# Order of the q and v projections inside the delta-rule group loop, and the ring depth of the token-major v tiles

A Trainium2 kernel in Tile, reviewed for correctness before it was run.

## The reference

~~~python
import math
import jax, jax.numpy as jnp
from jax import lax
import numpy as np
D_MODEL = 1024
BATCH = 1
SEQ = 1024
DEPTH = 2
N_MIXERS = 2
N_GDN_LAYERS = (DEPTH + 1) // 2
N_SSD_LAYERS = DEPTH // 2
CONV_K = 4
EPS = 1e-6
GDN_H_QK = 8
GDN_H_V = 16
GDN_DK = 128
GDN_DV = 128
GDN_QK_W = GDN_H_QK * GDN_DK
GDN_V_W = GDN_H_V * GDN_DV
GDN_CONV_C = 2 * GDN_QK_W + GDN_V_W
GDN_IN_W = GDN_CONV_C + GDN_V_W + 2 * GDN_H_V
GDN_CHUNK = 64
SSD_D_INNER = 2 * D_MODEL
SSD_HEADDIM = 64
SSD_H = SSD_D_INNER // SSD_HEADDIM
SSD_N = 128
SSD_G = 8
SSD_R = SSD_H // SSD_G
SSD_CONV_C = SSD_D_INNER + 2 * SSD_G * SSD_N
SSD_IN_W = SSD_D_INNER + SSD_CONV_C + SSD_H
SSD_CHUNK = 128
kernel_name = "hybrid_gdn_mamba2_interleaved"
def _rmsnorm(x, w):
    xf = x.astype(jnp.float32)
    y = xf * lax.rsqrt(jnp.mean(xf * xf, axis=-1, keepdims=True) + EPS)
    return (y * w.astype(jnp.float32)).astype(x.dtype)
def _l2norm(x):
    xf = x.astype(jnp.float32)
    return xf * lax.rsqrt(jnp.sum(xf * xf, axis=-1, keepdims=True) + EPS)
def _causal_conv(x, w):
    k = w.shape[0]
    c = x.shape[-1]
    return lax.conv_general_dilated(
        x, w[:, None, :].astype(x.dtype), (1,), [(k - 1, 0)],
        dimension_numbers=("NWC", "WIO", "NWC"), feature_group_count=c)
def _chunk_gated_delta_rule(q, k, v, g, beta):
    b, t, h, dk = q.shape
    dv = v.shape[-1]
    c = GDN_CHUNK
    n = t // c
    f32 = jnp.float32
    def blk(a):
        return a.astype(f32).reshape(b, n, c, h, a.shape[-1]).transpose(0, 3, 1, 2, 4)
    q, k, v = blk(q), blk(k), blk(v)
    g = g.astype(f32).reshape(b, n, c, h).transpose(0, 3, 1, 2)
    beta = beta.astype(f32).reshape(b, n, c, h).transpose(0, 3, 1, 2)
    gc = jnp.cumsum(g, axis=-1)
    tril = jnp.tril(jnp.ones((c, c), dtype=bool))
    strict = jnp.tril(jnp.ones((c, c), dtype=bool), k=-1)
    L = jnp.exp(jnp.where(tril, gc[..., :, None] - gc[..., None, :], -jnp.inf))
    kb = k * beta[..., None]
    vb = v * beta[..., None]
    kkt = jnp.einsum("bhncd,bhnsd->bhncs", kb, k) * L
    a_mat = jnp.where(strict, kkt, 0.0) + jnp.eye(c, dtype=f32)
    rhs = jnp.concatenate([vb, kb * jnp.exp(gc)[..., None]], axis=-1)
    sol = lax.linalg.triangular_solve(a_mat, rhs, left_side=True, lower=True,
                                      unit_diagonal=True)
    u, w = sol[..., :dv], sol[..., dv:]
    attn = jnp.einsum("bhncd,bhnsd->bhncs", q, k) * L
    q_dec = q * jnp.exp(gc)[..., None]
    k_dec = k * jnp.exp(gc[..., -1:] - gc)[..., None]
    g_last = jnp.exp(gc[..., -1])
    def step(S, inp):
        qd, kd, u_c, w_c, a_c, gl = inp
        v_new = u_c - jnp.einsum("bhcd,bhde->bhce", w_c, S)
        o = jnp.einsum("bhcd,bhde->bhce", qd, S) + jnp.einsum("bhcs,bhse->bhce", a_c, v_new)
        S = S * gl[..., None, None] + jnp.einsum("bhcd,bhce->bhde", kd, v_new)
        return S, o
    mv = lambda a: jnp.moveaxis(a, 2, 0)
    S0 = jnp.zeros((b, h, dk, dv), f32)
    _, o = lax.scan(step, S0, (mv(q_dec), mv(k_dec), mv(u), mv(w), mv(attn), mv(g_last)))
    return o.transpose(1, 0, 3, 2, 4).reshape(b, t, h, dv)
def _gated_deltanet(hid, w_in, conv_w, a_log, dt_bias, norm_w, w_out):
    b, t, _ = hid.shape
    proj = hid @ w_in
    qkv, z, b_raw, a_raw = jnp.split(
        proj, [GDN_CONV_C, GDN_CONV_C + GDN_V_W, GDN_CONV_C + GDN_V_W + GDN_H_V], axis=-1)
    qkv = jax.nn.silu(_causal_conv(qkv, conv_w))
    q, k, v = jnp.split(qkv, [GDN_QK_W, 2 * GDN_QK_W], axis=-1)
    rep = GDN_H_V // GDN_H_QK
    q = jnp.repeat(_l2norm(q.reshape(b, t, GDN_H_QK, GDN_DK)) * (GDN_DK ** -0.5), rep, axis=2)
    k = jnp.repeat(_l2norm(k.reshape(b, t, GDN_H_QK, GDN_DK)), rep, axis=2)
    v = v.reshape(b, t, GDN_H_V, GDN_DV)
    beta = jax.nn.sigmoid(b_raw.astype(jnp.float32))
    g = -jnp.exp(a_log.astype(jnp.float32)) * jax.nn.softplus(
        a_raw.astype(jnp.float32) + dt_bias.astype(jnp.float32))
    o = _chunk_gated_delta_rule(q, k, v, g, beta).astype(hid.dtype)
    o = _rmsnorm(o, norm_w) * jax.nn.silu(z.reshape(b, t, GDN_H_V, GDN_DV))
    return o.reshape(b, t, GDN_V_W) @ w_out
def _ssd_chunked(X, adt, Bm, Cm):
    b, t, h, p = X.shape
    q = SSD_CHUNK
    n = t // q
    f32 = jnp.float32
    X = X.astype(f32).reshape(b, n, q, SSD_G, SSD_R, p)
    adt = adt.astype(f32).reshape(b, n, q, SSD_G, SSD_R).transpose(0, 3, 4, 1, 2)
    Bm = Bm.astype(f32).reshape(b, n, q, SSD_G, SSD_N)
    Cm = Cm.astype(f32).reshape(b, n, q, SSD_G, SSD_N)
    acs = jnp.cumsum(adt, axis=-1)
    tril = jnp.tril(jnp.ones((q, q), dtype=bool))
    Lm = jnp.exp(jnp.where(tril, acs[..., :, None] - acs[..., None, :], -jnp.inf))
    cb = jnp.einsum("bnlgd,bnsgd->bgnls", Cm, Bm)
    y_diag = jnp.einsum("bgrnls,bnsgrp->bnlgrp", cb[:, :, None] * Lm, X)
    decay_states = jnp.exp(acs[..., -1:] - acs)
    states = jnp.einsum("bnsgd,bgrns,bnsgrp->bngrpd", Bm, decay_states, X)
    chunk_decay = jnp.exp(acs[..., -1])
    def step(S, inp):
        st, dec = inp
        return S * dec[..., None, None] + st, S
    S0 = jnp.zeros((b, SSD_G, SSD_R, p, SSD_N), f32)
    _, prev = lax.scan(step, S0, (jnp.moveaxis(states, 1, 0), jnp.moveaxis(chunk_decay, 3, 0)))
    prev = jnp.moveaxis(prev, 0, 1)
    y_off = jnp.einsum("bnlgd,bngrpd,bgrnl->bnlgrp", Cm, prev, jnp.exp(acs))
    return (y_diag + y_off).reshape(b, t, h, p)
def _mamba2(hid, w_in, conv_w, conv_b, dt_bias, a_log, d_skip, norm_w, w_out):
    b, t, _ = hid.shape
    proj = hid @ w_in
    z, xbc, dt = jnp.split(proj, [SSD_D_INNER, SSD_D_INNER + SSD_CONV_C], axis=-1)
    xbc = jax.nn.silu(_causal_conv(xbc, conv_w) + conv_b)
    xs, Bm, Cm = jnp.split(xbc, [SSD_D_INNER, SSD_D_INNER + SSD_G * SSD_N], axis=-1)
    xs = xs.reshape(b, t, SSD_H, SSD_HEADDIM)
    Bm = Bm.reshape(b, t, SSD_G, SSD_N)
    Cm = Cm.reshape(b, t, SSD_G, SSD_N)
    dt = jax.nn.softplus(dt.astype(jnp.float32) + dt_bias.astype(jnp.float32))
    A = -jnp.exp(a_log.astype(jnp.float32))
    y = _ssd_chunked(xs.astype(jnp.float32) * dt[..., None], A * dt, Bm, Cm)
    y = (y + xs.astype(jnp.float32) * d_skip.astype(jnp.float32)[:, None]).astype(hid.dtype)
    y = y.reshape(b, t, SSD_D_INNER) * jax.nn.silu(z)
    gs = SSD_D_INNER // SSD_G
    y = _rmsnorm(y.reshape(b, t, SSD_G, gs), norm_w.reshape(SSD_G, gs)).reshape(b, t, SSD_D_INNER)
    return y @ w_out
def _dt_bias_init(key, n):
    dt = jnp.exp(jax.random.uniform(key, (n,), minval=math.log(1e-3), maxval=math.log(1e-1)))
    return dt + jnp.log(-jnp.expm1(-dt))
def setup_inputs(seed: int = 0) -> dict:
    key = jax.random.key(seed)
    ks = jax.random.split(key, 20)
    nA, nB = N_GDN_LAYERS, N_SSD_LAYERS
    nrm = jax.random.normal
    return {
        "x": nrm(ks[0], (BATCH, SEQ, D_MODEL), jnp.float32),
        "norm_w": 1.0 + 0.01 * nrm(ks[1], (DEPTH, D_MODEL), jnp.float32),
        "gdn_w_in": nrm(ks[2], (nA, D_MODEL, GDN_IN_W), jnp.float32) * D_MODEL ** -0.5,
        "gdn_conv_w": nrm(ks[3], (nA, CONV_K, GDN_CONV_C), jnp.float32) * 0.5,
        "gdn_a_log": jnp.log(jax.random.uniform(ks[4], (nA, GDN_H_V), minval=1.0, maxval=16.0)),
        "gdn_dt_bias": jnp.stack([_dt_bias_init(kk, GDN_H_V) for kk in jax.random.split(ks[5], nA)]),
        "gdn_norm_w": 1.0 + 0.01 * nrm(ks[6], (nA, GDN_DV), jnp.float32),
        "gdn_w_out": nrm(ks[7], (nA, GDN_V_W, D_MODEL), jnp.float32) * GDN_V_W ** -0.5,
        "ssd_w_in": nrm(ks[8], (nB, D_MODEL, SSD_IN_W), jnp.float32) * D_MODEL ** -0.5,
        "ssd_conv_w": nrm(ks[9], (nB, CONV_K, SSD_CONV_C), jnp.float32) * 0.5,
        "ssd_conv_b": 0.01 * nrm(ks[10], (nB, SSD_CONV_C), jnp.float32),
        "ssd_dt_bias": jnp.stack([_dt_bias_init(kk, SSD_H) for kk in jax.random.split(ks[11], nB)]),
        "ssd_a_log": jnp.log(jax.random.uniform(ks[12], (nB, SSD_H), minval=1.0, maxval=16.0)),
        "ssd_d": 1.0 + 0.01 * nrm(ks[13], (nB, SSD_H), jnp.float32),
        "ssd_norm_w": 1.0 + 0.01 * nrm(ks[14], (nB, SSD_D_INNER), jnp.float32),
        "ssd_w_out": nrm(ks[15], (nB, SSD_D_INNER, D_MODEL), jnp.float32) * SSD_D_INNER ** -0.5,
        "final_norm_w": 1.0 + 0.01 * nrm(ks[16], (D_MODEL,), jnp.float32),
    }
def reference(x, norm_w, gdn_w_in, gdn_conv_w, gdn_a_log, gdn_dt_bias, gdn_norm_w, gdn_w_out,
              ssd_w_in, ssd_conv_w, ssd_conv_b, ssd_dt_bias, ssd_a_log, ssd_d, ssd_norm_w,
              ssd_w_out, final_norm_w):
    for i in range(DEPTH):
        hid = _rmsnorm(x, norm_w[i])
        j = i // N_MIXERS
        if i % N_MIXERS == 0:
            x = x + _gated_deltanet(hid, gdn_w_in[j], gdn_conv_w[j], gdn_a_log[j],
                                    gdn_dt_bias[j], gdn_norm_w[j], gdn_w_out[j])
        else:
            x = x + _mamba2(hid, ssd_w_in[j], ssd_conv_w[j], ssd_conv_b[j], ssd_dt_bias[j],
                            ssd_a_log[j], ssd_d[j], ssd_norm_w[j], ssd_w_out[j])
    return _rmsnorm(x, final_norm_w)
_first_inputs = setup_inputs
def setup_inputs(seed=0):
    import zlib
    import numpy as np
    out = dict(_first_inputs(seed))
    spreads = {}
    factors = {'norm_w': 3.785,
     'gdn_norm_w': 35.527,
     'ssd_conv_b': 49.768,
     'ssd_d': 64.0,
     'ssd_norm_w': 64.0,
     'final_norm_w': 32.838}
    for name, (base, spread) in spreads.items():
        noise = np.random.default_rng([zlib.crc32(name.encode()), seed]).standard_normal(out[name].shape)
        drawn = base * np.exp(spread * noise) if base else spread * noise
        out[name] = __import__('jax').numpy.asarray(drawn.astype(out[name].dtype))
    for name, factor in factors.items():
        out[name] = (out[name] * factor).astype(out[name].dtype)
    return out
_narrow_inputs = setup_inputs
def setup_inputs(seed=0):
    out = dict(_narrow_inputs(seed))
    wider = {'gdn_norm_w': 4.41, 'ssd_d': 12.0, 'ssd_norm_w': 10.82, 'final_norm_w': 6.45}
    for name, times in wider.items():
        mean = out[name].mean()
        out[name] = (mean + times * (out[name] - mean)).astype(out[name].dtype)
    return out
_drawn_inputs = setup_inputs
def setup_inputs(seed=0):
    import zlib
    import numpy as np
    out = dict(_drawn_inputs(seed))
    spreads = {}
    factors = {}
    for name, (base, spread) in spreads.items():
        noise = np.random.default_rng([zlib.crc32(name.encode()), seed]).standard_normal(out[name].shape)
        drawn = base * np.exp(spread * noise) if base else spread * noise
        out[name] = __import__('jax').numpy.asarray(drawn.astype(out[name].dtype))
    for name, factor in factors.items():
        out[name] = (out[name] * factor).astype(out[name].dtype)
    return out
~~~

## The kernel before

This version deadlocked:

~~~text
DeadlockException: Deadlock detected!
Tile gcrow_4101 (needed by I-4102, InstDMACopy from kernel.py::276) is waiting for a slot of tag 'gcr' of pool 'gw' (bufs=4); all of that tag's slots are held by gcrow_3247, gcrow_3252, gcrow_4055, gcrow_4060.
Tile lt_4089 (needed by I-4090, InstActivation from kernel.py::366) is waiting for a slot of tag 'LP' of pool 'gw' (bufs=4); all of that tag's slots are held by lt_4077, lt_4080, lt_4083, lt_4086.
Tile wr_4161 (needed by I-4162, InstDMACopy from kernel.py::183) is waiting for a slot of tag 'wr' (without tag= or offset=, a tile's tag is its name) of pool 'wring' (bufs=3); all of that tag's slots are held by wr_3447, wr_3759, wr_3765.
Tile wh_3449 (needed by I-3451, InstTensorCopy from kernel.py::70) is waiting for a slot of tag 'wh' (without tag= or offset=, a tile's tag is its name) of pool 'wring' (bufs=3); all of that tag's slots are held by wh_3143, wh_3149, wh_3443.
Tile qT_2851 (needed by I-3047, InstTensorScalarPtr from kernel.py::156) is waiting for a slot of tag 'qT' (without tag= or offset=, a tile's tag is its name) of pool 'gw' (bufs=3); all of that tag's slots are held by qT_1513, qT_1514, qT_2850.
Tile lt_3403 (needed by I-3404, InstActivation from kernel.py::546) is waiting for a slot of tag 'LS' of pool 'gw' (bufs=1); all of that tag's slots are held by lt_3264.
If the tiles on a line above must be live at the same time, raise bufs= for their tag or give some of them another tag.
[cut]
~~~

Parts that the change does not touch are left out, as marked.

~~~python
from contextlib import ExitStack, nullcontext
import concourse.bass as bass
import concourse.tile as tile
from concourse import mybir
from concourse._compat import with_exitstack
from concourse.masks import make_identity
F32 = mybir.dt.float32
F32R = mybir.dt.float32r
AF = mybir.ActivationFunctionType
ALU = mybir.AluOpType
AX = mybir.AxisListType
PSUM = bass.MemoryType.PSUM
EPS = 1e-6
P = 128
T = 1024
D = 1024
NT = T // P
KT = D // P
@with_exitstack
def hybrid_trunk(
    ctx: ExitStack,
    tc: tile.TileContext,
# ... lines 23 to 25 left out
):
# ... lines 27 to 30 left out
    const = ctx.enter_context(tc.tile_pool(name="const", bufs=1))
    apool = ctx.enter_context(tc.tile_pool(name="apool", bufs=2))
    wring = ctx.enter_context(tc.tile_pool(name="wring", bufs=3))
    cv = ctx.enter_context(tc.tile_pool(name="cv", bufs=2))
    st = ctx.enter_context(tc.tile_pool(name="st", bufs=3))
    psum = ctx.enter_context(tc.tile_pool(name="psum", bufs=2, space=PSUM))
    def ps(tag, bufs):
        return psum.tile([P, 512], F32, tag=tag, name=f"ps_{tag}", bufs=bufs)
# ... lines 39 to 42 left out
    ident = const.tile([P, P], F32, tag="ident", name="ident")
    make_identity(nc, ident)
    ones = const.tile([P, P], F32, tag="ones", name="ones")
    nc.gpsimd.memset(ones, 1.0)
    tri = const.tile([P, P], F32, tag="tri", name="tri")
    nc.gpsimd.affine_select(out=tri, in_=ones, pattern=[[1, P]], compare_op=ALU.is_ge,
                            fill=0.0, base=0, channel_multiplier=-1)
    expo = const.tile([P, 16], F32, tag="expo", name="expo")
# ... lines 51 to 55 left out
    def load_t(rows, tag):
        n = sum(r.shape[0] for r in rows)
        stage = cv.tile([P, 512], F32, tag="acc", name=f"stage_{tag}", bufs=3)
# ... lines 59 to 64 left out
        dst = const.tile([P, n], F32, tag=tag, name=tag)
# ... lines 66 to 71 left out
    def load_nw(pool, row):
        t = pool.tile([P, D], F32, tag="nw", name="nw", bufs=1)
        nc.sync.dma_start(t, row.partition_broadcast(P))
        return t
    def rms_rows(pool, xrow, nw):
        xn = pool.tile([P, D], F32, tag="xn", name="xn")
        ss = st.tile([P, 1], F32, tag="ss", name="ss")
        nc.scalar.activation(xn, xrow, AF.Square, accum_out=ss)
        r = st.tile([P, 1], F32, tag="rr", name="rr")
# ... lines 81 to 84 left out
    def rms_first(pool, xrow):
        xn = pool.tile([P, D], F32, tag="xn", name="xn")
        ss = st.tile([P, 2], F32, tag="ss2", name="ss2")
# ... lines 88 to 91 left out
    def rms_second(xrow, xn, ss, nw, emit):
        nc.scalar.activation(xn[:, 512:1024], xrow[:, 512:1024], AF.Square, accum_out=ss[:, 1:2])
        r = st.tile([P, 1], F32, tag="rr", name="rr")
# ... lines 95 to 101 left out
    def hid_tiles(pool):
        hid = {}
        tg = {"h": ("a0", "a1"), "l": ("a2", "a3")}
        for hl in "hl":
            for kh in range(2):
                for th in range(2):
                    hid[hl, kh, th] = pool.tile([P, 4, 512], F32R, tag=tg[hl][kh],
# ... lines 109 to 117 left out
    def load_w(w_in, col0, nco):
        res = []
        for kh in range(2):
            raw = wring.tile([P, 4, P], F32, tag="wr", name="wr", bufs=3)
            nc.sync.dma_start(raw[:, :, 0:nco],
                              w_in[kh * 512:(kh + 1) * 512, col0:col0 + nco].rearrange("(k p) c -> p k c", p=P))
            hi = wring.tile([P, 4, P], F32R, tag="wh", name="wh")
            lo = wring.tile([P, 4, P], F32R, tag="wl", name="wl")
# ... lines 126 to 152 left out
    def silu2(dst, src):
        th = cv.tile([P, 512], F32, tag="th", name="th")
        nc.scalar.activation(th, src, AF.Tanh, scale=0.5)
        nc.vector.scalar_tensor_tensor(out=dst, in0=th, scalar=1.0, in1=src, op0=ALU.add, op1=ALU.mult)
    def conv_halves(w_in, col0, hid, cw, ti, bias, emit):
        raws = []
        def consume(th, pt):
            raw = cv.tile([P, 515], F32, tag="raw", name="raw", bufs=3)
# ... lines 161 to 166 left out
            acc = cv.tile([P, 512], F32, tag="acc", name="acc", bufs=3)
# ... lines 168 to 177 left out
    def load_zw(pool, w_in, col0, tags, bufs):
        zh = pool.tile([P, KT, 256], F32R, tag=tags[0], name="zh", bufs=bufs)
        zl = pool.tile([P, KT, 256], F32R, tag=tags[1], name="zl", bufs=bufs)
        for k2 in range(4):
            raw = wring.tile([P, 2, 256], F32, tag="wr", name="wr", bufs=3)
# ... lines 183 to 185 left out
    def z_chunk(pool, hid, zw, n, z=None):
# ... lines 187 to 195 left out
        tz = pool.tile([P, 256], F32, tag="tz", name="tz", bufs=1)
        if z is None:
            z = pool.tile([P, 256], F32, tag="z", name="z", bufs=2)
# ... lines 199 to 215 left out
    def gates(pool, tmp, w_in, col0, hid, nm, nh, a0, finish):
        n = nh * NT
        raw = tmp[:, 0:T]
        wraw = wring.tile([P, KT, 32], F32, tag="wr", name="wraw", bufs=3)
        nc.sync.dma_start(wraw, w_in[:, col0:col0 + 32].rearrange("(k p) c -> p k c", p=P))
        w = wring.tile([P, KT, 64], F32R, tag="wh", name="wg")
# ... lines 222 to 241 left out
        def gt(tag):
            return pool.tile([P, nh, NT], F32, tag=tag, name=f"{tag}_{nm}", bufs=1)
# ... lines 244 to 272 left out
    G = {}
    def gc_rows(pool, tag, gcr, h, n4, bufs):
        t = pool.tile([P, 4, P], F32, tag=tag, name="gcrow", bufs=bufs)
# ... lines 276 to 279 left out
    def out_proj(yd, w_out, resid, wpools, npool, nw, on_rows, keep):
        def load_kq(nh, kq):
            hi = wpools[nh].tile([P, 4, 512], F32R, tag=("a0", "a0", "a1", "a1")[kq], name="woh", bufs=2)
            lo = wpools[nh].tile([P, 4, 512], F32R, tag=("a2", "a2", "a3", "a3")[kq], name="wol", bufs=2)
            for j in range(4):
                k = kq * 4 + j
                raw = wring.tile([P, 512], F32, tag="wr", name="wr", bufs=3)
# ... lines 287 to 290 left out
        for nh in range(2):
            for n in range(NT):
# ... lines 293 to 295 left out
                for kq in range(4):
                    yr = cv.tile([P, 4, P], F32, tag="acc", name="yr", bufs=3)
                    nc.sync.dma_start(yr, yd[n][kq * 512:(kq + 1) * 512, :].rearrange("(k p) t -> p k t", p=P))
                    yh = wring.tile([P, 4, P], F32R, tag="wh", name="yh")
                    yl = wring.tile([P, 4, P], F32R, tag="wl", name="yl")
# ... lines 301 to 307 left out
                xin = cv.tile([P, 512], F32, tag="th", name="xin")
# ... lines 309 to 312 left out
                else:
                    xrow = npool.tile([P, D], F32, tag="xr", name="xrow")
# ... lines 315 to 319 left out
    with tc.tile_pool(name="nrm0", bufs=2) as nrm:
        xrows = []
        for n in range(NT):
            xrow = nrm.tile([P, D], F32, tag="xrow", name="xrow", bufs=NT)
# ... lines 324 to 337 left out
    gnw_half = const.tile([P, 1], F32, tag="gnw", name="gnw_half")
    nc.vector.tensor_scalar_mul(gnw_half, vecs[:, 48:49], 0.5)
    def bcast(row, n, tag):
        t = const.tile([P, n], F32, tag=tag, name=tag)
# ... lines 342 to 353 left out
    with tc.tile_pool(name="gw", bufs=2) as gw:
# ... lines 355 to 362 left out
        GS = [dict() for _ in range(8)]
        def l_tile(tag, bufs, rows, hd, n):
            lt = gw.tile([P, P], F32, tag=tag, name="lt", bufs=bufs)
            nc.scalar.activation(lt, rows[:, n % 4, :], AF.Exp, bias=Gg["neggc"][:, hd, n:n + 1])
            return lt
        def k_halves(g):
            kT = GS[g]["kT"] = [gw.tile([P, 512], F32, tag="kT", name="kT", bufs=4) for _ in range(2)]
            yield from conv_halves(gw_in, 1024 + g * P, hid, cw_gdn, 8 + g, None,
                                   lambda th, acc: silu2(kT[th], acc))
        def k_products(g):
            kT = GS[g]["kT"]
            nte = GS[g]["nte"] = gw.tile([P, 16, P], F32, tag="nte", name="nte")
            sk2 = st.tile([P, NT], F32, tag="sk2", name="sk2")
            nbp = st.tile([P, 2, NT], F32, tag="nbp", name="nbp")
            rk = st.tile([P, NT], F32, tag="rk", name="rk")
            for q4 in range(2):
                rows = [gc_rows(gw, "gcr", Gg["gcr"], 2 * g + h, q4, 4) for h in range(2)]
                pk = ps_pt()
                for j in range(4):
                    kc = kT[q4][:, j * P:(j + 1) * P]
                    nc.tensor.matmul(pk[:, j * P:(j + 1) * P], kc, kc, start=True, stop=True)
                ns = slice(q4 * 4, q4 * 4 + 4)
# ... lines 385 to 387 left out
                                                   in1=ident, op0=ALU.mult, op1=ALU.mult, accum_out=sk2[:, n:n + 1])
                nc.vector.tensor_scalar_add(sk2[:, ns], sk2[:, ns], 4.0 * EPS)
                nc.vector.reciprocal(rk[:, ns], sk2[:, ns])
                nc.vector.tensor_tensor(out=nbp[:, :, ns], in0=nbeta[:, 2 * g:2 * g + 2, ns],
                                        in1=rk[:, ns].unsqueeze(1).broadcast_to([P, 2, 4]), op=ALU.mult)
                yield
                for j in range(4):
                    n = q4 * 4 + j
                    for h in range(2):
                        nc.vector.scalar_tensor_tensor(out=nte[:, h * 8 + n, :], in0=pk[:, j * P:(j + 1) * P],
                                                       scalar=nbp[:, h, n:n + 1],
                                                       in1=l_tile("LP", 4, rows[h], 2 * g + h, n),
                                                       op0=ALU.mult, op1=ALU.mult)
                if q4 == 0:
                    yield
            bp = GS[g]["bp"] = st.tile([P, 2, NT], F32, tag="bp", name="bp")
            nc.vector.tensor_scalar_mul(bp, nbp, -1.0)
            skh = GS[g]["skh"] = st.tile([P, NT], F32, tag="skh", name="skh")
            nc.gpsimd.tensor_tensor(out=skh, in0=sk2, in1=pos_half, op=ALU.pow)
            nc.gpsimd.tensor_scalar(out=skh, in0=skh, scalar1=0.5, scalar2=None, op0=ALU.mult)
        def inverse(g):
            nte = GS[g]["nte"]
            xd = tc.dram_tile([64, 32, 32], F32, name=f"xd{g}")
            dd = tc.dram_tile([4, 16, 16, 2, 32], F32, name=f"dd{g}")
            blk = [slice(32 * b, 32 * b + 32) for b in range(4)]
            for b in range(4):
                nc.sync.dma_start(xd[16 * b:16 * b + 16].rearrange("i s c -> s i c"), nte[blk[b], :, blk[b]])
            X = gw.tile([P, 32, 32], F32, tag="inv4", name="X")
            for hf in range(2):
                nc.sync.dma_start(X[64 * hf:64 * hf + 64], xd)
            nc.gpsimd.memset(X.rearrange("p s c -> p (s c)")[:, 0:1024:33], 1.0)
            Dt = gw.tile([P, 16, 32], F32, tag="inv2", name="Dt")
            nc.gpsimd.memset(Dt, 0.0)
            Df = Dt.rearrange("p r s -> p (r s)")
            nc.gpsimd.memset(Df[0:64, 0:512:34], 1.0)
            nc.gpsimd.memset(Df[64:128, 1:512:34], 1.0)
            for s in range(30, -1, -1):
                r0 = (s + 1) // 2
                nr, nj = 16 - r0, 32 - s
                tm = gw.tile([P, 512], F32, tag="inv2", name="tm")
                tv = tm[:, 0:nr * nj].rearrange("p (r j) -> p r j", j=nj)
                nc.vector.tensor_tensor(out=tv, in0=Dt[:, r0:, s:], in1=X[:, s:s + 1, s:].to_broadcast([P, nr, nj]),
                                        op=ALU.mult)
                nc.vector.tensor_reduce(out=Dt[:, r0:, s:s + 1], in_=tv, axis=AX.X, op=ALU.add)
                if s in (20, 14, 9, 4):
                    yield
            for hf in range(2):
                nc.sync.dma_start(dd[:, :, :, hf, :].rearrange("b i r s -> (b i) r s"), Dt[hf * 64:hf * 64 + 64])
            Ds = gw.tile([P, 16, 64], F32, tag="inv4", name="Ds")
            nc.gpsimd.memset(Ds[0:32, :, 32:64], 0.0)
            for b in range(4):
                cc = 32 * (b % 2)
                nc.sync.dma_start(Ds[blk[b], :, cc:cc + 32], dd[b].rearrange("i r h s -> (r h) i s"))
            yield
            for b in range(4):
                cc = 32 * (b % 2)
                nc.vector.transpose(nte[blk[b], :, blk[b]], Ds[blk[b], :, cc:cc + 32])
            b0, b1, b2, b3 = blk
            px = ps_pt().rearrange("p (i c) -> p i c", c=32)
            for i in range(16):
                nc.tensor.matmul(px[b1, i, :], nte[b0, i, b1], Ds[b0, i, 0:32], start=True, stop=True)
                nc.tensor.matmul(px[b3, i, :], nte[b2, i, b3], Ds[b2, i, 0:32], start=True, stop=True)
            X1 = gw.tile([P, 16, 32], F32, tag="inv2", name="X1")
            nc.scalar.copy(X1[b1], px[b1])
            nc.scalar.copy(X1[b3], px[b3])
            yield
            pe = ps_pt().rearrange("p (i c) -> p i c", c=32)
            for i in range(16):
                nc.tensor.matmul(pe[b0, i, :], X1[b1, i, :], nte[b1, i, b1], start=True, stop=True)
                nc.tensor.matmul(pe[b2, i, :], X1[b3, i, :], nte[b3, i, b3], start=True, stop=True)
                nc.tensor.matmul(pe[b1, i, :], nte[b1, i, b1], X1[b1, i, :], start=True, stop=True)
            nc.scalar.copy(nte[b0, :, b1], pe[b0])
            nc.scalar.copy(nte[b2, :, b3], pe[b2])
            nc.scalar.copy(Ds[b1, :, 0:32], pe[b1])
            yield
            lo_, hi_ = slice(0, 64), slice(64, 128)
            X2 = gw.tile([P, 16, 64], F32, tag="inv4", name="X2")
            def up(px, i):
                nc.tensor.matmul(px[hi_, i % 8, :], nte[lo_, i, hi_], Ds[lo_, i, :], start=True, stop=True)
            def down(pe, i):
                nc.tensor.matmul(pe[lo_, i % 8, :], X2[hi_, i, :], nte[hi_, i, hi_], start=True, stop=True)
            i2 = lambda: ps_pt().rearrange("p (i c) -> p i c", c=64)
            pxs = [i2(), i2()]
            for i in range(8):
                up(pxs[0], i)
            nc.scalar.copy(X2[hi_, 0:8, :], pxs[0][hi_])
            for i in range(8):
                up(pxs[1], 8 + i)
            nc.scalar.copy(X2[hi_, 8:16, :], pxs[1][hi_])
            yield
            pes = [i2()]
            for i in range(8):
                down(pes[0], i)
            nc.scalar.copy(nte[lo_, 0:8, hi_], pes[0][lo_])
            pes.append(i2())
            for i in range(8):
                down(pes[1], 8 + i)
            nc.scalar.copy(nte[lo_, 8:16, hi_], pes[1][lo_])
            yield
        def q_halves(g):
            qT = GS[g]["qT"] = [gw.tile([P, 512], F32, tag="qT", name="qT", bufs=3) for _ in range(2)]
            cq = GS[g]["cq"] = st.tile([P, NT], F32, tag="cq", name="cq")
            def emit(th, acc):
                silu2(qT[th], acc)
                later.append(lambda: stats(th))
            def stats(th):
                pt = ps_pt()
                for j in range(4):
                    turn_pe(pt[:, j * P:(j + 1) * P], qT[th][:, j * P:(j + 1) * P], ident)
                for j in range(4):
                    nc.scalar.activation(pt[:, j * P:(j + 1) * P], pt[:, j * P:(j + 1) * P], AF.Square,
                                         accum_out=cq[:, th * 4 + j:th * 4 + j + 1])
                if th == 1:
                    nc.gpsimd.tensor_scalar(out=cq, in0=cq, scalar1=4.0 * EPS, scalar2=EPS * P,
                                            op0=ALU.add, op1=ALU.mult)
            yield from conv_halves(gw_in, g * P, hid, cw_gdn, g, None, emit)
        def v_halves(g, h):
            vs = GS[g].setdefault("vs", {})
            def emit(th, acc):
                silu2(acc, acc)
                later.append(lambda: turn(th, acc))
            def turn(th, acc):
                vh = vs[h, th] = gw.tile([P, 4, P], F32, tag="vs", name="vs", bufs=6)
                pt = ps_pt()
                for j in range(4):
                    turn_pe(pt[:, j * P:(j + 1) * P], acc[:, j * P:(j + 1) * P], ident)
                for j in range(4):
                    n = th * 4 + j
                    nc.scalar.activation(vh[:, j, :], pt[:, j * P:(j + 1) * P], AF.Copy, scale=GS[g]["skh"][:, n:n + 1])
            yield from conv_halves(gw_in, 2048 + (2 * g + h) * P, hid, cw_gdn, 16 + 2 * g + h, None, emit)
        def z_weights(g):
            GS[g]["zw"] = load_zw(gw, gw_in, 4096 + g * 256, ("zh", "zl"), 1)
        hs = [slice(0, P), slice(P, 2 * P)]
        def scan(g):
            E = GS[g]
            kT, qT, nte, bp, vs, cq = (E[k] for k in ("kT", "qT", "nte", "bp", "vs", "cq"))
            hh = [2 * g, 2 * g + 1]
            cut = lambda a, n: a[n // 4][:, (n % 4) * P:(n % 4 + 1) * P]
            rows = {}
            A, C, Z, Y = {}, {}, {}, {}
            def prep(n):
                if n % 4 == 0:
                    for h in range(2):
                        rows[h] = gc_rows(gw, "gcr", Gg["gcr"], hh[h], n // 4, 4)
                kc, qc = cut(kT, n), cut(qT, n)
                pt = ps_tr()
                kt = None
                if n < NT - 1:
                    turn_pe(pt[:, 0:P], kc, ident)
                nc.tensor.matmul(pt[:, P:2 * P], kc, qc, start=True, stop=True)
                if n < NT - 1:
                    kt = gw.tile([P, 256], F32, tag="ktok", name="ktok", bufs=2)
                    for h in range(2):
                        nc.scalar.activation(kt[:, hs[h]], pt[:, 0:P], AF.Copy,
                                             scale=Gg["kdec"][:, hh[h], n:n + 1])
                att = gw.tile([P, 2, P], F32, tag="att", name="att", bufs=3)
                lt = gw.tile([P, 2, P], F32, tag="LS", name="lt", bufs=1)
                for h in range(2):
                    nc.scalar.activation(lt[:, h, :], rows[h][:, n % 4, :], AF.Exp,
                                         bias=Gg["neggc"][:, hh[h], n:n + 1])
                nc.vector.tensor_tensor(out=att, in0=pt[:, P:2 * P].unsqueeze(1).broadcast_to([P, 2, P]), in1=lt,
                                        op=ALU.mult)
                A[n] = kt, att
            def chain(n, S):
                kt, att = A[n]
                pp = ps_sc()
                if n == 0:
                    vpp = [vs[h, 0][:, 0, :] for h in range(2)]
                else:
                    pks = pp[:, 256:512]
                    nc.tensor.matmul(pks, cut(kT, n), S, start=True, stop=True)
                    vt = gw.tile([P, 256], F32, tag="vpp", name="vpp", bufs=1)
                    for h in range(2):
                        nc.vector.scalar_tensor_tensor(out=vt[:, hs[h]], in0=pks[:, hs[h]],
                                                       scalar=negc[:, hh[h], n:n + 1],
                                                       in1=vs[h, n // 4][:, n % 4, :], op0=ALU.mult, op1=ALU.add)
                    vpp = [vt[:, hs[h]] for h in range(2)]
                yield S
                for h in range(2):
                    nc.tensor.matmul(pp[:, hs[h]], nte[:, h * 8 + n, :], vpp[h], start=True, stop=True)
                p = gw.tile([P, 256], F32, tag="p", name="p", bufs=2)
                for h in range(2):
                    nc.scalar.activation(p[:, hs[h]], pp[:, hs[h]], AF.Copy, scale=bp[:, h, n:n + 1])
                C[n] = p, S
                yield S
                if n == NT - 1:
                    yield None
                    return
                psu = ps_sc()
                for h in range(2):
                    nc.tensor.matmul(psu[:, hs[h]], kt[:, hs[h]], p[:, hs[h]], start=True, stop=True)
                Sn = gw.tile([P, 256], F32, tag="S", name="S", bufs=3)
                if n == 0:
                    nc.vector.tensor_copy(Sn, psu[:, 0:256])
                else:
                    for h in range(2):
                        nc.vector.scalar_tensor_tensor(out=Sn[:, hs[h]], in0=S[:, hs[h]],
                                                       scalar=Gg["egl"][:, hh[h], n:n + 1], in1=psu[:, hs[h]],
                                                       op0=ALU.mult, op1=ALU.add)
                yield Sn
            def output(n):
                _, att = A.pop(n)
                p, S = C.pop(n)
                z = Z.pop(n)
                po = ps_sc()
                if n > 0:
                    pq = po[:, 256:512]
                    nc.tensor.matmul(pq, cut(qT, n), S, start=True, stop=True)
                for h in range(2):
                    nc.tensor.matmul(po[:, hs[h]], att[:, h, :], p[:, hs[h]], start=True, stop=True)
                o = gw.tile([P, 256], F32, tag="o", name="o", bufs=2)
                if n == 0:
                    nc.vector.tensor_copy(o, po[:, 0:256])
                else:
                    qs = o
                    for h in range(2):
                        nc.scalar.activation(qs[:, hs[h]], pq[:, hs[h]], AF.Copy, scale=Gg["egc"][:, hh[h], n:n + 1])
                    nc.vector.tensor_tensor(out=o, in0=po[:, 0:256], in1=qs, op=ALU.add)
                so = st.tile([P, 2], F32, tag="so", name="so")
                yn = gw.tile([P, 256], F32, tag="yn", name="yn", bufs=2)
                for h in range(2):
                    nc.scalar.activation(yn[:, hs[h]], o[:, hs[h]], AF.Square, accum_out=so[:, h:h + 1])
                nc.gpsimd.tensor_scalar(out=so, in0=so, scalar1=1.0 / P, scalar2=cq[:, n:n + 1],
                                        op0=ALU.mult, op1=ALU.add)
                nc.gpsimd.tensor_tensor(out=so, in0=so, in1=neg_half[:, 0:2], op=ALU.pow)
                for h in range(2):
                    nc.vector.scalar_tensor_tensor(out=yn[:, hs[h]], in0=o[:, hs[h]], scalar=so[:, h:h + 1],
                                                   in1=z[:, hs[h]], op0=ALU.mult, op1=ALU.mult)
                Y[n] = yn
            def store(n):
                yn = Y.pop(n)
                pt = ps_tr()
                for h in range(2):
                    turn_pe(pt[:, hs[h]], yn[:, hs[h]], ident)
                yg = gw.tile([P, 2, P], F32, tag="yg", name="yg", bufs=1)
                nc.scalar.activation(yg.rearrange("p h t -> p (h t)"), pt[:, 0:256], AF.Copy, scale=gnw_half)
                nc.sync.dma_start(yd0[n][g * 256:(g + 1) * 256, :].rearrange("(h p) t -> p h t", p=P), yg)
            S = None
            prep(0)
            if g == 7:
                zt = [gw.tile([P, 2, 256], F32, tag=t, name="z7", bufs=b)
                      for t, b in (("kT", 4), ("kT", 4), ("vs", 6), ("vs", 6))]
            for n in range(NT):
                link = chain(n, S)
                with tc.high_priority(60):
                    next(link)
                if n > 1:
                    store(n - 2)
                if n < NT - 1:
                    prep(n + 1)
                if n in E.get("Zp", ()):
                    Z[n] = E["Zp"].pop(n)
                elif g < 7:
                    Z[n] = z_chunk(gw, hid, E["zw"], n)
                elif n < 4:
                    for m in (2 * n, 2 * n + 1):
                        Z[m] = z_chunk(gw, hid, E["zw"], m, zt[m // 2][:, m % 2, :])
                with tc.high_priority(60):
                    next(link)
                yield
                with tc.high_priority(60):
                    S = next(link)
                if n > 0:
                    output(n - 1)
                yield
            output(NT - 1)
            store(NT - 2)
            yield
            store(NT - 1)
        def chain_halves(*its):
            for it in its:
                yield from it
        gates0 = gates(gw, gw.tile([P, 2048], F32, tag="nte", name="gtmp"), gw_in, 6144, hid, "g", 16, 16, g_finish)
        k0 = k_halves(0)
        for c in "GKGGK":
            next(gates0 if c == "G" else k0, None)
        Gg = G["g"]
        negc, nbeta = Gg["negc"], Gg["nbeta"]
        def js_of(g):
            js = []
            if g < 7:
                js = [q_halves(g + 1), v_halves(g + 1, 0), v_halves(g + 1, 1)]
            if g < 6:
                js.append(k_halves(g + 2))
            return chain_halves(*js)
        def once(f, *a):
            f(*a)
            yield
        def early_z():
            Zp = GS[0]["Zp"] = {}
            zt = gw.tile([P, 2, 256], F32, tag="vs", name="z0", bufs=6)
            for n in range(3):
                Zp[n] = z_chunk(gw, hid, GS[0]["zw"], n, zt[:, n, :] if n < 2 else None)
                yield
        J = chain_halves(q_halves(0), v_halves(0, 0), v_halves(0, 1), k_halves(1))
        todo = {"J": J, "P": k_products(0), "I": inverse(0), "Q": k_products(1), "Z": once(z_weights, 0), "K": js_of(0),
                "Y": early_z()}
        for c in "PPPPJJJJJJJ":
            next(todo[c], None)
        with tc.manual_schedule(engines={mybir.EngineType.DVE}):
            for c in "ZIYIYIYIIJQQQII":
                next(todo[c], None)
        for c in "JI":
            for _ in todo[c]:
                pass
        flush()
        for _ in todo["Q"]:
            pass
        for g in range(8):
            J = todo["K"] if g == 0 else js_of(g)
            I = inverse(g + 1) if g < 7 else iter(())
            S = scan(g)
            order = tc.manual_schedule(engines={mybir.EngineType.PE}) if 0 < g < 7 else nullcontext()
            with order:
                for slot in range(8):
                    next(S, None)
                    next(J, None)
                    next(S, None)
                    next(I, None)
                for _ in I:
                    pass
                flush()
                next(S, None)
                if g < 6:
                    for _ in k_products(g + 2):
                        pass
                next(S, None)
            if g < 7:
                z_weights(g + 1)
    bpool = ctx.enter_context(tc.tile_pool(name="bpool", bufs=2))
    hid2 = hid_tiles(apool)
    with tc.tile_pool(name="nrm1", bufs=2) as nrm:
        nw = load_nw(nrm, norm_w[1])
        def rows_mid(n, xrow, norm):
            nc.sync.dma_start(x1d[n][:, 512:1024], xrow[:, 512:1024])
            norm(lambda kh, xn: to_hid(kh, xn, hid2, n))
        out_proj(yd0, gw_out, lambda n: x[n * P:(n + 1) * P, :], (apool, bpool), nrm, nw, rows_mid, x1d)
    yd1 = [tc.dram_tile([2048, P], F32, name=f"y1d{n}") for n in range(NT)]
    xfd = [tc.dram_tile([P, D], F32, name=f"xfd{n}") for n in range(NT)]
    with tc.tile_pool(name="sw", bufs=2) as sw:
        def s_finish(gt, ba, sp, kdec, egc, neggc):
            ldt, dtd, egh = gt("ldt"), gt("dtd"), gt("egh")
            nc.vector.tensor_scalar(out=ldt, in0=sp, scalar1=0.25, scalar2=1e-37, op0=ALU.mult, op1=ALU.max)
            nc.scalar.activation(ldt, ldt, AF.Ln)
            nc.vector.tensor_tensor(out=ldt, in0=ldt, in1=neggc, op=ALU.add)
            nc.vector.tensor_tensor(out=dtd, in0=sp, in1=kdec, op=ALU.mult)
            nc.vector.tensor_scalar_mul(egh, egc, 0.5)
            return dict(ldt=ldt, dtd=dtd, egh=egh)
        gs = gates(sw, bpool.tile([P, 2048], F32, tag="a3", name="gtmp", bufs=2), sw_in, 6144, hid2, "s", 32, 0, s_finish)
        GS = [dict() for _ in range(8)]
        v4 = lambda a: a.rearrange("p (h c) -> p h c", c=64)
        def bc_halves(g):
            BC = GS[g]["BC"] = bpool.tile([P, 2, T], F32, tag="a0", name="BC", bufs=2)
            for i, (col, ti) in enumerate(((4096 + g * P, 16 + g), (5120 + g * P, 24 + g))):
                yield from conv_halves(sw_in, col, hid2, cw_ssd, ti, cb_ssd[:, ti:ti + 1],
                                       lambda th, acc, i=i: silu2(BC[:, i, th * 512:(th + 1) * 512], acc))
        def x_halves(g):
            xs = GS[g]["xs"] = bpool.tile([P, NT, 256], F32, tag="a1", name="xs", bufs=2)
            for i in range(2):
                ti = 2 * g + i
                def emit(th, acc, i=i):
                    silu2(acc, acc)
                    later.append(lambda: turn(th, acc, i))
                def turn(th, acc, i):
                    pt = ps_pt()
                    for j in range(4):
                        turn_pe(pt[:, j * P:(j + 1) * P], acc[:, j * P:(j + 1) * P], ident)
                    nc.scalar.activation(xs[:, th * 4:th * 4 + 4, i * P:(i + 1) * P],
                                         pt.rearrange("p (n c) -> p n c", c=P), AF.Copy, scale=0.5)
                yield from conv_halves(sw_in, 2048 + ti * P, hid2, cw_ssd, ti, cb_ssd[:, ti:ti + 1], emit)
        def scan(g):
            h0 = 4 * g
            BC, xs, zw = GS[g]["BC"], GS[g]["xs"], GS[g]["zw"]
            bc4 = lambda a, n: a[:, h0:h0 + 4, n:n + 1].broadcast_to([P, 4, 64])
            rows, A, Y = {}, {}, {}
            def prep(n):
                if n % 4 == 0:
                    for h in range(4):
                        rows[h] = gc_rows(sw, "gcrow", Gs["gcr"], h0 + h, n // 4, 4)
                c = slice(n * P, (n + 1) * P)
                BT, CT, xn_ = BC[:, 0, c], BC[:, 1, c], xs[:, n, :]
                pt = ps_tr()
                nc.tensor.matmul(pt[:, 0:P], BT, CT, start=True, stop=True)
                btok = xw = None
                if n < NT - 1:
                    turn_pe(pt[:, P:2 * P], BT, ident)
                    xw = sw.tile([P, 256], F32, tag="xw", name="xw")
                    nc.gpsimd.tensor_tensor(out=v4(xw), in0=v4(xn_), in1=bc4(dtd, n), op=ALU.mult)
                    btok = sw.tile([P, P], F32, tag="bt", name="bt")
                    nc.scalar.activation(btok, pt[:, P:2 * P], AF.Copy, scale=0.5)
                lt = sw.tile([P, 4, P], F32, tag="L", name="lt")
                for h in range(4):
                    nc.scalar.activation(lt[:, h, :], rows[h][:, n % 4, :], AF.Exp, bias=ldt[:, h0 + h, n:n + 1])
                mts = sw.tile([P, 4, P], F32, tag="M", name="mt")
                nc.vector.tensor_tensor(out=mts, in0=pt[:, 0:P].unsqueeze(1).broadcast_to([P, 4, P]), in1=lt,
                                        op=ALU.mult)
                t2 = sw.tile([P, 256], F32, tag="t2", name="t2")
                nc.gpsimd.tensor_tensor(out=v4(t2), in0=v4(xn_),
                                        in1=dskip[:, h0:h0 + 4].unsqueeze(2).broadcast_to([P, 4, 64]), op=ALU.mult)
                A[n] = btok, xw, mts, t2
            def main(n, S, z):
                c = slice(n * P, (n + 1) * P)
                CT, xn_ = BC[:, 1, c], xs[:, n, :]
                btok, xw, mts, t2 = A.pop(n)
                So = S
                if n < NT - 1:
                    pst = ps_sc()
                    nc.tensor.matmul(pst[:, 0:256], btok, xw, start=True, stop=True)
                    S = sw.tile([P, 256], F32, tag="S", name="S")
                    if n == 0:
                        nc.vector.tensor_copy(S, pst[:, 0:256])
                    else:
                        nc.gpsimd.tensor_tensor(out=v4(S), in0=v4(So), in1=bc4(Gs["egl"], n), op=ALU.mult)
# ... lines 801 to 809 left out
                y = sw.tile([P, 256], F32, tag="y", name="y")
                nc.vector.tensor_tensor(out=y, in0=py[:, 0:256], in1=t2, op=ALU.add)
                if n > 0:
                    t1 = sw.tile([P, 256], F32, tag="t1", name="t1", bufs=1)
# ... lines 814 to 816 left out
                so = st.tile([P, 2], F32, tag="so", name="so")
                yn = sw.tile([P, 256], F32, tag="yn", name="yn", bufs=2)
# ... lines 819 to 825 left out
            def store(n):
                yn = Y.pop(n)
                pt = ps_tr()
                yg = sw.tile([P, 2, P], F32, tag="yg", name="yg")
# ... lines 830 to 835 left out
            S = None
            Z = {}
            prep(0)
            if g == 7:
                zt = bpool.tile([P, NT, 256], F32, tag="a0", name="z7", bufs=2)
            for n in range(NT):
                if g < 7:
                    Z[n] = z_chunk(sw, hid2, zw, n)
                elif n < 4:
                    for m in (2 * n, 2 * n + 1):
                        Z[m] = z_chunk(sw, hid2, zw, m, zt[:, m, :])
                if n < NT - 1:
                    prep(n + 1)
                S = main(n, S, Z.pop(n))
# ... lines 850 to 858 left out
        for g in range(-1, 8):
            its = [bc_halves(g + 1) if g >= 0 else bc0, x_halves(g + 1)] if g < 7 else []
            J = (y_ for it in its for y_ in it)
            S = scan(g) if g >= 0 else iter(())
# ... lines 863 to 871 left out
    with tc.tile_pool(name="nrm2", bufs=2) as nrm:
# ... lines 873 to 876 left out
_INS = ["x", "norm_w", "gdn_w_in", "gdn_conv_w", "gdn_a_log", "gdn_dt_bias", "gdn_norm_w", "gdn_w_out",
        "ssd_w_in", "ssd_conv_w", "ssd_conv_b", "ssd_dt_bias", "ssd_a_log", "ssd_d", "ssd_norm_w", "ssd_w_out",
        "final_norm_w"]
def kernel(**inputs):
# ... lines 881 to 887 left out
    for name in _INS:
        a = _np.ascontiguousarray(inputs[name])
        arrays[f"in_{name}_dram"] = a
        args.append(nc.dram_tensor(f"in_{name}_dram", a.shape, _mybir.dt.from_np(a.dtype), kind="ExternalInput").ap())
    args.append(nc.dram_tensor("out_0_dram", (1, T, D), F32, kind="ExternalOutput").ap())
# ... lines 893 to 897 left out
~~~

## The change

The group loop runs scan(g) with TensorE held to program order for groups 1 to 6, while the next group's projections are interleaved one half per slot. The change projects both v heads first and q afterwards, so that the second qT half of the next group is written only once the scan has finished with the first qT half of its own group. This keeps qT at three buffers. Because the v tiles now arrive earlier, their ring grows from six to seven, and every user of the tag is given the same depth.

~~~diff
--- before.py
+++ after.py
@@ -506,9 +506,9 @@
             def emit(th, acc):
                 silu2(acc, acc)
                 later.append(lambda: turn(th, acc))
             def turn(th, acc):
-                vh = vs[h, th] = gw.tile([P, 4, P], F32, tag="vs", name="vs", bufs=6)
+                vh = vs[h, th] = gw.tile([P, 4, P], F32, tag="vs", name="vs", bufs=7)
                 pt = ps_pt()
                 for j in range(4):
                     turn_pe(pt[:, j * P:(j + 1) * P], acc[:, j * P:(j + 1) * P], ident)
                 for j in range(4):
@@ -625,9 +625,9 @@
             S = None
             prep(0)
             if g == 7:
                 zt = [gw.tile([P, 2, 256], F32, tag=t, name="z7", bufs=b)
-                      for t, b in (("kT", 4), ("kT", 4), ("vs", 6), ("vs", 6))]
+                      for t, b in (("kT", 4), ("kT", 4), ("vs", 7), ("vs", 7))]
             for n in range(NT):
                 link = chain(n, S)
                 with tc.high_priority(60):
                     next(link)
@@ -665,18 +665,18 @@
         negc, nbeta = Gg["negc"], Gg["nbeta"]
         def js_of(g):
             js = []
             if g < 7:
-                js = [q_halves(g + 1), v_halves(g + 1, 0), v_halves(g + 1, 1)]
+                js = [v_halves(g + 1, 0), v_halves(g + 1, 1), q_halves(g + 1)]
             if g < 6:
                 js.append(k_halves(g + 2))
             return chain_halves(*js)
         def once(f, *a):
             f(*a)
             yield
         def early_z():
             Zp = GS[0]["Zp"] = {}
-            zt = gw.tile([P, 2, 256], F32, tag="vs", name="z0", bufs=6)
+            zt = gw.tile([P, 2, 256], F32, tag="vs", name="z0", bufs=7)
             for n in range(3):
                 Zp[n] = z_chunk(gw, hid, GS[0]["zw"], n, zt[:, n, :] if n < 2 else None)
                 yield
         J = chain_halves(q_halves(0), v_halves(0, 0), v_halves(0, 1), k_halves(1))
~~~

## The check

The check is the build for the chip, then a run in the instruction-level simulator with its race detector on. The run must end, and the outputs must be finite and agree with the reference within bounds. The ways it can end:

A. it passes
B. a data race: two accesses to the same memory (SBUF, PSUM or DRAM) that nothing orders, a PSUM bank conflict among them
C. a semaphore race: a wait that different increments can meet, or an increment or clear that is not ordered with a wait and can change what the wait sees
D. deadlock or hang: instructions wait on each other for ever, whether the build finds the cycle, the simulator stops, or the run times out
E. NaN or inf turns up in an output or on the way
F. wrong values: finite, but they differ from the reference by more than the check allows
G. a read of memory that was never written or still holds another tile's data, or an access out of bounds
H. the build refuses the kernel: no space, an operand or instruction that the hardware rules do not allow, or a check of the builder such as low-precision accumulation
I. the chip stops the program with an error

## The review, before the run

**How the old order locked.** `js_of` supplies eight halves, one per slot. The old message agrees: the weight tiles `wh_3143` and `wh_3443` are about 300 instructions apart, which is two slots. q half 1 was therefore written in slot 1, when `qT` (bufs=3) held both halves of group g and half 0 of g+1. The slot it needed is freed by `output(3)`, which runs in the second part of slot 4. Under `manual_schedule` on PE, the transposes in `stats(1)` stood ahead of that matmul, so nothing could move.

**Criterion used.** Slots of a tag go out in written order. If every first write finds a slot when the program is followed in written order, the earliest unissued instruction can always proceed. That holds with PE fixed as well.

**qT, new order.** q half 0 falls in slot 4 with `qT(g)[0]` and `qT(g)[1]` live, so it is the third tile. Half 1 falls in slot 5. `output(3)` was issued in slot 4, so `qT(g)[0]` is free and three suffice. `qT(g)[1]` ends at `output(NT - 1)`, well before slot 4 of the next group.

**vs, groups 1 to 6.** `turn` is deferred through `later`, apparently by one half, so first writes fall in slots 1 to 4. Four tiles of g are live at first, giving five and then six. `chain(3)` in slot 3 is the last reader of `vs[h, 0]`, and it precedes that slot's J step. The count then falls to four, so seven is enough. Even without the deferral the peak is seven.

**vs, group 0.** `z0` also sits in this tag until `output(1)`, in the second part of slot 2. In slot 2 the live tiles are four v(0), `z0` and one v(1), so the new one is the seventh. Six would not suffice in written order; seven does.

**vs and kT, group 7.** `z7` takes two `vs` tiles beside at most four of v(7), at most six of seven. It takes two `kT` tiles beside two, four of four. All `bufs` values for `vs` now agree.

**kT.** The k halves stay in slots 6 and 7. `kT(g)[0]` ends at `chain(3)`. `kT(g)[1]` ends at the first step of `chain(7)`, ahead of slot 7's J.

**Other rings.** These hold in written order:
- `att` peaks at three and `S` at three.
- `p`, `z` and `ktok` peak at two.
- `nte(g)` is free before `k_products(g + 2)`.
- `inv2` and `inv4` are reused only after their readers.

**Values and Python order.**
- `turn` reads `GS[g]["skh"]` earlier than before, but `k_products(g+1)` was exhausted in the previous group. For group 1, `todo["Q"]` is drained before the loop.
- `GS[g]["qT"]` and `cq` exist before `scan(g)` first reads them.
- For g=6 the last `stats(1)` is left to `flush()`, which still precedes scan(7).
- No arithmetic, shape, dtype or PSUM layout changes. Reordering independent projections leaves every value the same.

**Space, the least trusted place.** One more `vs` tile costs 2048 bytes per partition.
- Always open: apool 65536, wring 18432, cv about 16480, const about 3400, st about 1150.
- The visible `gw` tags with seven `vs` sum to 104448. The total is about 209440.
- The Trainium skill's SBUF page gives about 208 KiB usable, leaving about 3400 for the `gt` tiles of `gates` at 512 each.
- Six of these are evident: `neggc`, `kdec`, `egc`, `egl`, `negc`, `nbeta`. They fit with a few hundred bytes over. A seventh would be on the edge, but `tmp` has 1024 spare columns for intermediates such as `ba` and `sp`.

The omitted lines decide this, so refusal for space is the main rival. Another lock hidden behind the first, in psum tags whose depths are not shown, comes next.

Chances: A 0.51, B 0.01, C 0.01, D 0.15, E 0.01, F 0.04, G 0.03, H 0.23, I 0.01.

Forecast: A.

## The result

The version passed the check.

## Why

Order of steps, reading `js_of` as one half per loop slot; the body of `conv_halves` is partly left out. In slot n the first `next(S, None)` issues `chain(n)`'s first two steps and `prep(n + 1)`. Then `next(J, None)` issues one projection half. The second `next(S, None)` issues the state update and `output(n - 1)`.

**qT, three buffers.** In the earlier version q came first, so its halves stood in slots 0 and 1. In code order the list was `qT_1513`, `qT_1514`, `qT_2850`, then `qT_2851`. The last reader of a group's half 0 is `nc.tensor.matmul(pq, cut(qT, n), S, start=True, stop=True)` in `output(3)`, in slot 4, later in the code than the write of `qT_2851`. That write waited for a slot held by the three tiles before it. Where TensorE is held to program order, the transposes in `stats(1)`, which read the second half, stand ahead of the `output(3)` matmul that would free the slot. That closes a cycle.

With `js = [v_halves(g + 1, 0), v_halves(g + 1, 1), q_halves(g + 1)]` the q halves fall in slots 4 and 5. Half 0 is the third live tile. Half 1 comes after `output(3)`, which has freed half 0 of the scanned group. Three suffice.

**vs, now seven.** Moving v forward puts its tiles beside the four of the running scan. `vs[h, 0]` is last read by `chain(3)` in slot 3, ahead of that slot's J step. For groups 1 to 6 the count reaches six if `turn` lags one half, seven if it does not. In group 0 the tile `z0` stays until `output(1)` in slot 2, so slot 2 counts seven in written order with the lag. Without the lag it would be eight, but group 0 runs under `nullcontext()`, so program order alone does not make TensorE stall behind that tile. In group 7, `z7` takes two beside at most four.

**kT, four buffers.** The k halves remain in slots 6 and 7. Half 0 of the scanned group ends at `chain(3)`, half 1 at the first step of `chain(7)`, ahead of slot 7's J step. The two `z7` tiles make four of four.

**Other lines of the old message.** The tags `gcr`, `LP`, `wr`, `wh` and `LS` kept their depths, and this version builds and runs. Their waits in the old message were therefore not separate shortages under the new order; they fit a stall spreading from one cycle.

**Values.** `turn` reads `GS[g]["skh"]` in an earlier slot, but the `k_products` that fills it is exhausted before that scan starts. For g = 6 the last `stats(1)` is covered by `flush()`, before `scan(7)` reads `cq`. The arithmetic is unchanged, and the run agreed with the reference.

**Small changes to recount, none run.** Putting k ahead of q would write the second new `kT` half before `chain(7)`, a fifth live tile in written order against four buffers; no visible TensorE instruction reads that half before `k_products`, so whether it would lock is open. Raising `vs` to seven with q still first would leave the `qT` count, and by the argument above the cycle, as it was.

**Not settled.** Six `vs` buffers with the new order was not run, so whether the seventh is required or only spare is open. The old message does not name the group that locked. The pass shows that the extra 2048 bytes per partition fit, but not how much is left.

## On a chip

The pass says nothing about speed.

## The review in hindsight

The forecast was right. The deciding step was to place both q halves against `output(3)`: "Half 1 falls in slot 5. `output(3)` was issued in slot 4, so `qT(g)[0]` is free and three suffice." The second was to count `vs` separately for group 0, where `z0` shares the tag, and for group 7, where `z7` does. The criterion of following first writes in written order suits a version with TensorE held to program order, and is only sufficient, which the review respected.

One support was stated without its count, though nothing printed contradicts it. "The old message agrees: the weight tiles `wh_3143` and `wh_3443` are about 300 instructions apart, which is two slots" reads a slot count from a gap in tile numbers without counting the instructions of a slot. The conclusion does not need it, since the number of halves in `js_of` gives the same placement.

The sentence "Even without the deferral the peak is seven" stands under groups 1 to 6 and holds there. The review did not repeat that check for group 0, where the same assumption gives eight in slot 2, and the `nullcontext()` branch, not the count, would have had to close that case.

Space was rightly named as the place of least trust; the lines that settle it are left out, and the build settled it.

## What to carry to other kernels

When interleaved work is reordered under an engine held to program order, recount every ring in written order: for each first write, list the live tiles and find the last reader that frees a slot, and check that this reader stands earlier in the code. Moving one producer later moves another earlier, so recount the second one's ring too, including tiles that borrow its tag in the first and last trips. In a long deadlock message, look for the line whose waiter stands in code ahead of the instruction that frees its holder; other lines may only be the stall spreading.
